# A change to a kernel

A Trainium2 kernel in raw Bass. Each change is traced through the code before it is run; then its result is given, and at the end why.

## The inputs

From the reference program:

~~~python
D_MODEL = 1024
BATCH = 1
SEQ = 512
DEPTH = 2
GRID_W = 64
NUM_MIXERS = 2
HEAD_DIM = 64
MIX_WIDTH = D_MODEL
A_HEADS = MIX_WIDTH // HEAD_DIM
A_WIN_ROWS = 8
A_WIN_COLS = 16
B_Q_HEADS = MIX_WIDTH // HEAD_DIM
B_KV_HEADS = 4
B_QBLK = 128
ROPE_THETA = 10000.0
ROPE_SECTION = HEAD_DIM // 2
PLE_DIM = 256
NORM_EPS = 1e-6
DEPTH_2 = 1
NSA_HEADS = 8
NSA_KV = 2
NSA_REP = NSA_HEADS // NSA_KV
RWKV_HEADS = 8
NSA_WIDTH = NSA_HEADS * HEAD_DIM
RWKV_WIDTH = RWKV_HEADS * HEAD_DIM
MIX_WIDTH_2 = NSA_WIDTH + RWKV_WIDTH
KV_WIDTH = NSA_KV * HEAD_DIM
ROPE_DIM = HEAD_DIM // 4
ROPE_THETA_2 = 500000.0
CMP_BLOCK = 32
CMP_STRIDE = 16
CMP_HIDDEN = 256
SEL_BLOCK = 64
SEL_TOPK = 8
WINDOW = 512
Q_BLOCK = 128
DECAY_RANK = 64
ICLR_RANK = 64
RWKV_SHIFT_WIDTH = 3 * RWKV_WIDTH + DECAY_RANK + ICLR_RANK
IN_SIZES = (NSA_WIDTH, KV_WIDTH, KV_WIDTH, KV_WIDTH, KV_WIDTH, KV_WIDTH, KV_WIDTH,
            3 * NSA_HEADS, NSA_WIDTH, RWKV_SHIFT_WIDTH, RWKV_WIDTH)
RMS_EPS = 1e-6
def setup_inputs(seed=0):
    out = dict(first_inputs(seed))
    for name, value in second_inputs(seed + 1).items():
        if name != "x":
            out[name + "_2"] = value
    return out
def setup_inputs(seed=0):
    import zlib
    import numpy as np
    out = dict(_drawn_inputs(seed))
    spreads = {}
    factors = {'norm_g': 5.456,
     'a_rpb': 6.865,
     'b_q_norm': 8.0,
     'b_k_norm': 8.0,
     'ple_norm_g': 12.869,
     'cmp_pos_k_2': 8.0,
     'cmp_w1_k_2': 3.064,
     'cmp_w2_k_2': 2.768,
     'cmp_pos_v_2': 5.071,
     'decay_up_2': 8.0,
     'k_k_2': 21.249,
     'gn_w_2': 2.815,
     'gn_b_2': 7.459}
    for name, (base, spread) in spreads.items():
        noise = np.random.default_rng([zlib.crc32(name.encode()), seed]).standard_normal(out[name].shape)
        drawn = base * np.exp(spread * noise) if base else spread * noise
        out[name] = __import__('jax').numpy.asarray(drawn.astype(out[name].dtype))
    for name, factor in factors.items():
        out[name] = (out[name] * factor).astype(out[name].dtype)
    return out
~~~

## The kernel

This version passes the check below. Parts that the changes do not touch are left out, as marked.

~~~python
import math
from contextlib import ExitStack
import numpy as np
import concourse.bass as bass
from concourse import mybir
F32 = mybir.dt.float32
F32R = mybir.dt.float32r
BF16 = mybir.dt.bfloat16
I32 = mybir.dt.int32
ALU = mybir.AluOpType
ACT = mybir.ActivationFunctionType
X = mybir.AxisListType.X
P = 128
D = 1024
T = 512
NT = T // P
KB = D // P
HD = 64
GW, GR = 64, 8
# ... lines 20 to 31 left out
    def add(name, a):
        nonlocal n
        a = np.asarray(a, np.float64).reshape(P, -1).astype(np.float32)
        at[name] = (n, a.shape[1])
        n += a.shape[1]
        parts.append(a)
# ... lines 38 to 75 left out
def program(nc, A, out):
    ctx = ExitStack()
    with ctx:
        def sb(name, shape, dt=F32):
            return ctx.enter_context(nc.sbuf_tensor(name, shape, dt))
        second = {}
# ... lines 82 to 104 left out
        scratch = nc.dram_tensor("rpb_rows", [16, 1024], F32, kind="Internal").ap()
# ... lines 106 to 108 left out
        def ap(base, dims, off=0):
            return bass.AP(base.tensor, base.offset + off, [list(base.ap[0])] + [list(d) for d in dims])
        def area(o, n):
            assert o + n <= NARENA
            return arena[:, o:o + n]
# ... lines 114 to 119 left out
        for name, src in (("norm0", A["norm_g"][0:1]), ("norm1", A["norm_g"][1:2]),
                          ("ple0", A["ple_norm_g"][0:1]), ("ple1", A["ple_norm_g"][1:2]),
                          ("norm2", A["norm_g_2"]), ("mu", A["shift_mu_2"]), ("w0", A["decay_w0_2"]),
                          ("a0", A["iclr_a0_2"]), ("kk", A["k_k_2"]), ("ka", A["k_a_2"]), ("rk", A["r_k_2"]),
                          ("gnw", A["gn_w_2"]), ("gnb", A["gn_b_2"]),
                          ("posk", A["cmp_pos_k_2"].rearrange("a b c -> a (b c)")),
# ... lines 126 to 133 left out
        halves, HI, splits = [], {}, []
        def cols(w, a, b):
            return w.rearrange("(k p) n -> p k n", p=P)[:, :, a:b]
        def load(name, src, shape, split=True):
            HI[name] = len(halves)
            if split:
                splits.append(len(halves))
# ... lines 141 to 163 stand in the diff
        for n in range(2):
            load(("Cog", n), cols(w_in2, 1304 + 256 * n, 1560 + 256 * n), (KB, 256))
        load(("R", 6), cols(w_in2, 3352, 3480), (KB, P))
        for n in (2, 3, 0, 1, 4, 5):
            load(("R", n), cols(w_in2, 1816 + 256 * n, 2072 + 256 * n), (KB, 256))
        for n in range(2):
            load(("Rg", n), cols(w_in2, 3480 + 256 * n, 3736 + 256 * n), (KB, 256))
        for part in range(2):
# ... lines 172 to 193 left out
        def W3(name):
            n = HI[name]
            k, m = halves[n][1]
            return parts(high_slot(n)[:, 0:k * m], raw_slot(n)[:, 0:k * m], k)
        filled = sem("filled")
        drained = {"a": sem("drained_by_scalar"), "v": sem("drained_by_vector")}
# ... lines 200 to 219 left out
        def S(name):
            if name not in made:
                made[name] = sem(name)
            return made[name]
        order, slot, J, who, nth, count = [], {}, {}, {}, {}, {"a": 0, "v": 0}
        def take(eng, key):
            eng.wait_ge(filled, J[key] + 1)
            return bank[slot[key]]
        given = {"a": 0, "v": 0}
        def give(ins, key):
            given[who[key]] += 1
            assert nth[key] == given[who[key]], (key, nth[key], given)
            ins.then_inc(drained[who[key]], 1)
        def evacuated(eng, key):
            eng.wait_ge(drained[who[key]], nth[key])
        qT = area(0, 4096).rearrange("p (j t) -> p j t", j=8)
        kT = area(4096, 4096).rearrange("p (j t) -> p j t", j=8)
        va = area(8192, 4096).rearrange("p (i n) -> p i n", i=NT)
        G = area(12288, 4096).rearrange("p (j t) -> p j t", j=8)
        xn = area(16384, 2048).rearrange("p (b d) -> p b d", b=2)
        th = area(18432, 1024).rearrange("p (b d) -> p b d", b=2)
# ... lines 241 to 248 left out
        low = {"norm0": area(21504, 4096), "ple0": area(4096, 4096), "norm1": area(0, 4096), "ple1": area(4096, 4096),
               "norm2": x[:, :, :].rearrange("p i d -> p (i d)")}
        o_high = area(0, 4096)
# ... lines 252 to 259 stand in the diff
        tabq = area(7168, 512).rearrange("p (s n) -> p s n", s=2)
        tabk = area(7680, 512).rearrange("p (s n) -> p s n", s=2)
        gqk = area(27616, 128)
        kB = area(8320, 1024).rearrange("p (i n) -> p i n", i=NT)
# ... lines 264 to 270 stand in the diff
        pB = [area(23552 + 512 * n, 512) for n in range(4)] + [area(16384 + 512 * n, 512) for n in range(4)]
# ... lines 272 to 274 left out
        q2 = area(0, 2048).rearrange("p (i n) -> p i n", i=NT)
        q2r = area(2048, 2048).rearrange("p (i n) -> p i n", i=NT)
# ... lines 277 to 279 left out
        vS = area(12288, 1024).rearrange("p (i b n) -> p i b n", i=NT, b=2)
# ... lines 281 to 291 left out
        kd = area(21184, 2048).rearrange("p (i b n) -> p i b n", i=NT, b=2)
# ... lines 293 to 337 left out
        half_last = {}
        @block.tensor
        def _(pe):
            def begin(key, consumer, apart=False):
                n = len(order)
                if n >= NBANK:
                    evacuated(pe, order[n - NBANK])
                order.append(key)
                if not apart:
                    opened.append(key)
                slot[key], who[key] = n % NBANK, consumer
                return bank[slot[key]]
            opened = []
            def end(ins, key=None):
                key = key or opened.pop(0)
                J[key] = len(J)
                count[who[key]] += 1
                nth[key] = count[who[key]]
                ins.then_inc(filled, 1)
# ... lines 357 to 367 left out
            def turn(tag, i):
                pe.wait_ge(S("xn_" + tag), i + 1)
                for hf in range(2):
                    turn_half(tag, i, hf, xn[:, i % 2, :])
            def need3(name):
                pe.wait_ge(s_wlo, splits.index(HI[name]) + 1)
            def used3(name):
                half_last[HI[name]] = len(J) - 1
            def three(o, left, right, start, stop):
                mm(o, left[0], right[0], start, False)
                mm(o, left[0], right[1], False, False)
                return mm(o, left[1], right[0], False, stop)
            def fm3(key, consumer, name, c0, act, ready=None, read=None):
                b = begin(key, consumer)
                w = W3(name)
                for k in range(KB):
                    if ready:
                        ready(k)
                    ins = three(b[:, :], [v[:, k, c0:c0 + P] for v in w], [v[:, k, :] for v in act], k == 0, k == KB - 1)
                    if read and k % 2 and k < KB - 1:
                        ins.then_inc(S(read), 1)
                end(ins)
            def tm3(key, consumer, w, i, c0, act, nk=KB, ready=None, m=256):
                b = begin(key, consumer)
                for k in range(nk):
                    if ready:
                        ready(k)
# ... lines 395 to 432 stand in the diff
                            b = begin(("pT", l, k), "v")
# ... lines 434 to 436 left out
            def ple(l, after):
# ... lines 438 to 459 stand in the diff
            b = begin("vec", "a")
            end(nc.tensor.transpose(b[:, 0:P], vrow[:, :], ident))
# ... lines 462 to 483 stand in the diff
                    b = [begin(("AS", 4 * j + 2 * hf + e), "v") for e in range(2)]
# ... lines 485 to 518 left out
            def spreadA(j):
# ... lines 520 to 523 left out
                for q, o in ((448, 0), (0, 64)):
# ... lines 525 to 531 stand in the diff
                if 1 <= j < 9:
# ... lines 533 to 535 left out
                    pvA(j - 2)
# ... lines 537 to 552 stand in the diff
                pe.wait_ge(S("B_rope_k"), i + 1)
# ... lines 554 to 603 left out
            act2 = act3("norm2")
            need3("Ckv")
# ... lines 606 to 620 stand in the diff
            pe.wait_ge(S("C_flat"), 2)
            b = begin("hid", "v", apart=True)
# ... lines 623 to 920 left out
            def out_part(half, n, i, pieces=4):
                key = ("CO", half, n, i)
                w = W(("CO", half, n))
                src = (mixA, mixB)[half]
# ... lines 925 to 1042 left out
        def _(act):
# ... lines 1044 to 1047 left out
            for src, n in rows:
                act.dma_start(vrow[c:c + n, :], src).then_inc(s_vrow, 16)
                c += n
            act.dma_start(x[:, 3, :], xin[3 * CT:]).then_inc(s_x[3], 16)
            def copy(o, i, scale=1.0):
                return nc.scalar.activation(o, i, ACT.Copy, scale=scale)
# ... lines 1054 to 1067 left out
            def high(upto):
                while split[0] < len(splits) and splits[split[0]] <= upto:
                    n = splits[split[0]]
                    act.wait_ge(raw_loaded[n % NRAW], 16 * (n // NRAW + 1))
                    if split[0] >= NHI:
                        act.wait_ge(filled, half_last[splits[split[0] - NHI]] + 1)
                    m = halves[n][1][0] * halves[n][1][1]
                    nc.scalar.activation(rounded(high_slot(n)[:, 0:m]), raw_slot(n)[:, 0:m], ACT.Copy).then_inc(s_whi, 1)
                    split[0] += 1
# ... lines 1077 to 1079 left out
                  .then_inc(S("hi_" + tag), 1)
# ... lines 1081 to 1095 stand in the diff
            def loaded(i):
                act.wait_ge(s_x[i], 16)
            for i in range(3):
                loaded(i)
                square("norm0", i, 0)
            key = "vec"
            b = take(act, key)
            give(copy(vec[:, :], b[:, 0:P]), key)
            high_tile("norm0", 0)
            high(0)
            loaded(3)
            square("norm0", 3, 0)
# ... lines 1108 to 1126 stand in the diff
                        j = (2 * n + s) % 8
                        if n < 4:
                            copy(qT[:, j, 0:448], b[:, 64:512], 0.125)
                            give(copy(qT[:, j, 448:512], b[:, 0:64], 0.125), key)
                        else:
                            give(copy(kT[:, j, :], b[:, :]), key)
                else:
                    for s in range(2):
                        k = 2 * (n - 12) + s
                        b = take(act, ("A", n, s))
# ... lines 1137 to 1143 stand in the diff
                    act.wait_ge(S("A_min"), u + 1)
# ... lines 1145 to 1151 left out
            def ptA_copy(j):
                for u in range(4 * j, 4 * j + 3):
                    key = ("AT", u)
                    b = take(act, key)
                    if j >= 2:
                        act.wait_ge(filled, J[("AO_", j - 2)] + 1)
# ... lines 1158 to 1170 left out
            def ple(l, tag, col, after):
                act.wait_ge(s_pp[l], 16)
                nc.scalar.activation(rounded(pw_hi), pw_lo, ACT.Copy).then_inc(S("pw_high"), 1)
# ... lines 1174 to 1183 stand in the diff
                def drain(n, i):
                    key = ("PG", l, n, i)
                    u = 4 * n + i
# ... lines 1187 to 1205 stand in the diff
            ple(0, "AO", 4, square1)
            def drain_B(n, i):
# ... lines 1208 to 1235 stand in the diff
                    b = take(act, key)
                    give(copy(qT[:, 4 * hf:4 * hf + 4, i * P:(i + 1) * P], b[:, :].rearrange("p (j t) -> p j t", j=4)), key)
# ... lines 1238 to 1240 left out
            for s in range(16 + 2):
                if s < 16:
                    for u in range(4 * s, 4 * s + 4):
# ... lines 1244 to 1246 left out
                        if u >= 8:
                            act.wait_ge(filled, J[("BT", u - 8)] + 1)
# ... lines 1249 to 1251 left out
                if 1 <= s < 17:
                    for m in range(4):
                        key = ("BT", 4 * (s - 1) + m)
                        b = take(act, key)
                        if s >= 3:
                            act.wait_ge(filled, J[("BO_", s - 3)] + 1)
# ... lines 1258 to 1279 left out
            def tanhs(keys, name, first=0):
                for k, key in enumerate(keys, first):
# ... lines 1282 to 1284 left out
                    nc.scalar.activation(thC[:, k % 2, :], b[:, :], ACT.Tanh, scale=0.5).then_inc(S(name), 1)
# ... lines 1286 to 1308 stand in the diff
            give(copy(gt[:, :, :], b[:, 0:96].rearrange("p (i n) -> p i n", i=NT)), "bgT")
            b = take(act, "hid")
            nc.scalar.activation(thh, b[:, 0:256], ACT.Tanh, scale=0.5).then_inc(S("C_thh"), 1)
# ... lines 1312 to 1349 left out
            for s in range(NSTEP + 1):
                if s < NSTEP:
                    for m in range(4):
# ... lines 1353 to 1358 left out
                        if u >= 8:
                            act.wait_ge(filled, J[("NT", u - 8)] + 1)
# ... lines 1361 to 1465 left out
        def _(dve):
# ... lines 1467 to 1471 left out
            TT, TS, STT = nc.vector.tensor_tensor, nc.vector.tensor_scalar, nc.vector.scalar_tensor_tensor
# ... lines 1473 to 1516 left out
                TT(rounded(v), v, read_back(tile_of(hTf, tag, i, hf)), ALU.subtract).then_inc(S("lo3_" + tag), 1)
# ... lines 1518 to 1520 left out
            def norm_after(tag, col, last):
                last(0)
                last(1)
                scale_tile(tag, col, 0)
                last(2)
                scale_tile(tag, col, 1)
                gain_tile(tag, 0)
                last(3)
                gain_tile(tag, 1)
                scale_tile(tag, col, 2)
                scale_tile(tag, col, 3)
# ... lines 1532 to 1537 left out
            scale_tile("norm0", 0, 0)
            evacuated(dve, "vec")
            gain_tile("norm0", 0)
            scale_tile("norm0", 0, 1)
            scale_tile("norm0", 0, 2)
            gain_tile("norm0", 1)
            gain_tile("norm0", 2)
            scale_tile("norm0", 0, 3)
            gain_tile("norm0", 3)
# ... lines 1547 to 1557 left out
            def frontA(j):
                for u in range(4 * j, 4 * j + 4):
# ... lines 1560 to 1563 left out
                    if j >= 2:
                        dve.wait_ge(filled, J[("AT", u - 8)] + 1)
# ... lines 1566 to 1579 left out
            def last_copyA(j):
                key = ("AT", 4 * j + 3)
                b = take(dve, key)
                if j >= 2:
                    dve.wait_ge(filled, J[("AO_", j - 2)] + 1)
# ... lines 1585 to 1594 left out
            for j in range(8 + 2):
                if j < 8:
                    frontA(j)
                if 1 <= j < 9:
                    sumsA(j - 1)
# ... lines 1600 to 1643 stand in the diff
            low_tile3("norm1")
# ... lines 1645 to 1647 left out
            for n, (dst, sc) in enumerate(((tabq, 0.125), (tabk, 1.0))):
# ... lines 1649 to 1651 left out
                for hf in range(2):
                    for s in range(2):
                        a = 32 * s + 16 * hf
                        STT(ap(dst[:, 1, :], [(64, 4), (1, 16)], a), ap(tab, [(64, 4), (1, 16)], NT * HD + a), sc,
                            ap(g, [(0, 4), (1, 16)], 32 * s + 16 * (1 - hf)), ALU.mult, ALU.mult)\
# ... lines 1657 to 1673 stand in the diff
                TT(ap(a, [(64, nh), (1, 64)]), v, ap(tabs[:, 0, :], [(0, nh), (1, 64)], 64 * i), ALU.mult)\
                    .then_inc(S("B_rope_t"), 1)
                for hf in range(2):
                    TT(ap(b, [(64, nh), (32, 2), (1, 16)], 16 * hf), ap(src, [(64, nh), (32, 2), (1, 16)], 16 * (1 - hf)),
# ... lines 1678 to 1681 left out
                if last:
                    TT(src, a[:, 0:64 * nh], b[:, 0:64 * nh], ALU.add).then_inc(S("B_rope"), 1)
# ... lines 1684 to 1686 left out
            def gates_B(k):
                key = ("B", 6 + k // 2, k % 2)
                b = take(dve, key)
                dve.wait_ge(S("B_tanh"), k + 1)
# ... lines 1691 to 1757 left out
            for n in range(2):
# ... lines 1759 to 1761 left out
                for g in range(2):
                    for par in range(2):
                        for hi in range(2):
                            src = ap(b[64 * g:64 * g + 64, :], [(2, 8), (16, 31)], 16 * hi + par)
# ... lines 1766 to 1776 left out
            def gatesC(keys, name, dst, first=0):
                for k, key in enumerate(keys, first):
# ... lines 1779 to 1785 stand in the diff
# ... lines 1786 to 1789 left out
                TT(r4[0], part(src, 0), tabs("cos2"), ALU.mult).then_inc(S("C_rt"), 1)
                TT(r4[1], part(src, 8), tabs("sin2"), ALU.mult).then_inc(S("C_rt"), 1)
                TT(r4[2], part(src, 8), tabs("cos2"), ALU.mult).then_inc(S("C_rt"), 1)
                TT(r4[3], part(src, 0), tabs("sin2"), ALU.mult).then_inc(S("C_rt"), 1)
                dve.wait_ge(S("C_rt"), 4 * n + 4)
                TT(part(dst, 0), r4[0], r4[1], ALU.subtract).then_inc(S("C_rope"), 1)
                TT(part(dst, 8), r4[2], r4[3], ALU.add).then_inc(S("C_rope"), 1)
# ... lines 1797 to 1824 left out
            def softmax_c(i):
                if i >= 2:
                    dve.wait_ge(filled, J[("ct", i - 2)] + 1)
# ... lines 1828 to 1957 left out
            def add_half(half, n, i):
# ... lines 1959 to 1964 left out
                xs = x[:, i, 512 * n:512 * n + 512]
# ... lines 1966 to 2105 left out
        def _(pool):
# ... lines 2107 to 2110 left out
            def load_bias(h):
                src = bass.AP(scratch.tensor, h * 1024 + 49, [[1, 16], [64, 8], [1, 512]])
                pool.dma_start(ext[:, h % 2, :], src).then_inc(s_ext[h % 2], 16)
            def lower(n0, n1=None):
                for n in range(n0, (n0 if n1 is None else n1) + 1):
                    if n in splits:
                        pool.wait_ge(s_whi, splits.index(n) + 1)
                        m = halves[n][1][0] * halves[n][1][1]
                        r = raw_slot(n)[:, 0:m]
                        nc.gpsimd.tensor_tensor(rounded(r), r, read_back(high_slot(n)[:, 0:m]), ALU.subtract)\
                            .then_inc(s_wlo, 1)
            def low_half(tag, i, hf, n):
                pool.wait_ge(S("hi_" + tag), n)
                v = tile_of(low[tag], tag, i, hf)
                nc.gpsimd.tensor_tensor(rounded(v), v, read_back(tile_of(hTf, tag, i, hf)), ALU.subtract)\
                    .then_inc(S("lo_" + tag), 1)
# ... lines 2127 to 2157 left out
            lower(2, HI[("A", 12)])
            pool.wait_ge(s_cst, 16)
            mask = C("nbr")
            for h in range(16):
# ... lines 2162 to 2168 stand in the diff
                o = bias[h % 4]
# ... lines 2170 to 2186 left out
            for l in range(2):
# ... lines 2188 to 2190 left out
                src = A["p"][l, 0].rearrange("(r c) d -> c r d", r=GR)
                for i in range(NT):
# ... lines 2193 to 2199 stand in the diff
                else:
# ... lines 2201 to 2223 stand in the diff
                evacuated(pool, ("R", s))
# ... lines 2225 to 2234 left out
        def _(sp):
# ... lines 2236 to 2238 left out
            for n, (src, (k, m)) in enumerate(halves):
# ... lines 2240 to 2242 left out
                if n >= NRAW:
# ... lines 2244 to 2255 stand in the diff
            sp.wait_ge(filled, half_last[HI[("Rg", 1)]] + 1)
# ... lines 2257 to 2286 left out
~~~

## The check

Each version is built for the chip and then run in the instruction-level simulator with its race detector on. The run must end, and the outputs must be finite and agree with the reference within bounds. A version can fail by a data race, a semaphore race, a deadlock, NaN or inf, wrong values, a read of memory that it has not written, or a refusal by the build. The simulator fills memory that was never written with NaN and refuses most reads of bytes that still belong to an earlier tile.

## Change 1, to the kernel above

~~~diff
--- before.py
+++ after.py
@@ -141,23 +141,32 @@
             halves.append((src, shape))
         def half(name, w, n):
             load(name, cols(w, 256 * n, 256 * n + 256), (KB, 256))
-        AORD = list(range(8, 12)) + list(range(8)) + list(range(12, 16))
+        def wide_load(name, w, c):
+            for part in range(2):
+                src = w[512 * part:512 * part + 512, c:c + 512].rearrange("(k p) n -> p k n", p=P)
+                load(name + (part,), src, (4, 512))
+        for n in range(2):
+            wide_load(("Av", n), A["a_w_in"][0], 2048 + 512 * n)
+        AORD = list(range(8)) + list(range(12, 16))
         for n in AORD:
             half(("A", n), A["a_w_in"][0], n)
-        for n in range(4):
-            half(("AO", n), A["a_w_out"][0], n)
-        for n in range(4):
-            half(("PG", 0, n), A["ple_w_gate"][0], n)
-        for n in range(10):
+        for n in range(2):
+            wide_load(("AO", n), A["a_w_out"][0], 512 * n)
+        for n in range(2):
+            wide_load(("PG", 0, n), A["ple_w_gate"][0], 512 * n)
+        for n in range(3):
+            wide_load(("B", n), A["b_w_in"][0], 512 * n)
+        for n in range(6, 10):
             half(("B", n), A["b_w_in"][0], n)
-        for n in range(4):
-            half(("BO", n), A["b_w_out"][0], n)
-        for n in range(4):
-            half(("PG", 1, n), A["ple_w_gate"][1], n)
+        for n in range(2):
+            wide_load(("BO", n), A["b_w_out"][0], 512 * n)
+        for n in range(2):
+            wide_load(("PG", 1, n), A["ple_w_gate"][1], 512 * n)
         w_in2 = A["w_in_2"][0]
-        for name, a, b in (("Ckv", 512, 768), ("Csel", 768, 1024), (("Cq", 0), 0, 256), (("Cq", 1), 256, 512),
-                           ("Cwin", 1024, 1280), ("Cbg", 1280, 1408)):
-            load(name, cols(w_in2, a, b), (KB, b - a))
+        load("Ckv", cols(w_in2, 512, 768), (KB, 256))
+        wide_load(("Csw",), w_in2, 768)
+        wide_load(("Cq",), w_in2, 0)
+        load("Cbg", cols(w_in2, 1280, 1408), (KB, P))
         for n in range(2):
             for name, w in (("W1K", A["cmp_w1_k_2"][0]), ("W1V", A["cmp_w1_v_2"][0])):
                 load((name, n), w[1024 * n:1024 * n + 1024].rearrange("(k p) n -> p k n", p=P), (8, 256), False)
@@ -252,8 +261,8 @@
         p_tm = area(20480, 1024).rearrange("p (i n) -> p i n", i=NT)
         p_T = area(21504, 1024).rearrange("p (k t) -> p k t", k=2)
         p_lo = area(19456, 1024).rearrange("p (k t) -> p k t", k=2)
-        thp = area(22528, 1024).rearrange("p (b d) -> p b d", b=4)
-        tp = area(24576, 512).rearrange("p (b d) -> p b d", b=2)
+        thp = area(22528, 2048).rearrange("p (b d) -> p b d", b=4)
+        tp = area(24576, 1024).rearrange("p (b d) -> p b d", b=2)
         pw_lo, pw_hi = area(8192, 2048), area(10240, 2048)
         kTB = area(4096, 2048).rearrange("p (g t) -> p g t", g=4)
         vB = area(6144, 1024).rearrange("p (i n) -> p i n", i=NT)
@@ -264,7 +273,7 @@
         qB = area(19456, 4096).rearrange("p (i n) -> p i n", i=NT)
         t1B = area(23552, 1024)
         t2B = area(24576, 1024)
-        sqB = area(25600, 512).rearrange("p (b d) -> p b d", b=2)
+        sqB = area(25600, 1024).rearrange("p (b d) -> p b d", b=2)
         tkB = area(9344, 512)
         kD = area(9856, 2048).rearrange("p (i n) -> p i n", i=NT)
         ptB = area(19456, 4096).rearrange("p (b e k t) -> p b e k t", b=2, e=2, k=4)
@@ -395,38 +404,50 @@
                     ins = three(b[:, 0:m], [v[:, k, i * P:(i + 1) * P] for v in act], [v[:, k, c0:c0 + m] for v in w],
                                 k == 0, k == nk - 1)
                 end(ins)
-            def tail(jobs, tag):
-                for i in range(3):
-                    jobs(i)
-                turn(tag, 0)
-                jobs(3)
-                turn(tag, 1)
-            def head(tag, jobs):
-                for i in range(NT):
-                    def ready(k):
-                        if k % 4 == 0 and i < 3:
-                            pe.wait_ge(S("lo_" + tag), 2 * i + k // 4 + 1)
-                        elif k % 4 == 0:
-                            pe.wait_ge(S("lo3_" + tag), k // 4 + 1)
-                    jobs(i, ready)
-                    if i < 2:
-                        turn(tag, i + 2)
+            wide_banks = {}
+            def wide(name, consumer, part, i, act, ready=None):
+                key = name + (i,)
+                if part == 0:
+                    wide_banks[key] = begin(key, consumer, apart=True)
+                b = wide_banks[key]
+                w = W3(name + (part,))
+                for k in range(4):
+                    if ready:
+                        ready(4 * part + k)
+                    ins = three(b[:, :], [v[:, 4 * part + k, i * P:(i + 1) * P] for v in act], [v[:, k, :] for v in w],
+                                part == 0 and k == 0, part == 1 and k == 3)
+                if part:
+                    end(ins, key)
+                elif i == NT - 1:
+                    J[name + ("first part",)] = half_last[HI[name + (0,)]] = len(J)
+                    ins.then_inc(filled, 1)
+            def wide_all(name, consumer, act):
+                for part in range(2):
+                    need3(name + (part,))
+                    for i in range(NT):
+                        wide(name, consumer, part, i, act)
+                used3(name + (1,))
+            def lo_ready(tag, i):
+                def ready(k):
+                    if k % 4 == 0 and i < 3:
+                        pe.wait_ge(S("lo_" + tag), 2 * i + k // 4 + 1)
+                    elif k % 4 == 0:
+                        pe.wait_ge(S("lo3_" + tag), k // 4 + 1)
+                return ready
             def act3(tag):
                 return parts(hTf, low[tag], KB)
             def out_proj(tag, l):
                 act = parts(o_high, hTf, KB)
                 def ready(k):
                     pe.wait_ge(S("o_low"), 8 * l + k + 1)
-                for n in range(4):
-                    need3((tag, n))
-                    def jobs(i):
-                        tm3((tag, n, i), "v", W3((tag, n)), i, 0, act, ready=ready if (n, i) == (0, 0) else None)
-                    if n < 3:
+                for n in range(2):
+                    for part in range(2):
+                        need3((tag, n, part))
                         for i in range(NT):
-                            jobs(i)
-                    else:
-                        tail(jobs, f"ple{l}")
-                    used3((tag, n))
+                            wide((tag, n), "v", part, i, act, ready if (n, i) == (0, 0) else None)
+                            if (n, part) == (1, 1) and i >= 2:
+                                turn(f"ple{l}", i - 2)
+                    used3((tag, n, 1))
                     if n == 0:
                         pe.wait_ge(s_p[l], 16 * NT)
                         for k in range(2):
@@ -438,22 +459,25 @@
                 act = act3(f"ple{l}")
                 pw = parts(pw_hi, pw_lo, 2)
                 pT = tuple(rounded(v[:, :, :]) for v in (p_T, p_lo))
-                for n in range(4):
-                    need3(("PG", l, n))
+                tag = f"ple{l}"
+                for n in range(2):
+                    need3(("PG", l, n, 0))
+                    for i in range(NT):
+                        wide(("PG", l, n), "a", 0, i, act, lo_ready(tag, i) if n == 0 else None)
+                        if n == 0 and i < 2:
+                            turn(tag, i + 2)
+                    need3(("PG", l, n, 1))
                     if n == 0:
                         evacuated(pe, ("pT", l, 1))
                         pe.wait_ge(S("pw_low"), l + 1)
-                    def jobs(i, ready=None):
-                        tm3(("PG", l, n, i), "a", W3(("PG", l, n)), i, 0, act, ready=ready)
-                        tm3(("PP", l, n, i), "v", pw, i, 256 * n, pT, nk=2)
-                    if n == 0:
-                        head(f"ple{l}", jobs)
-                    elif n == 3 and after:
-                        tail(jobs, after)
-                    else:
-                        for i in range(NT):
-                            jobs(i)
-                    used3(("PG", l, n))
+                    for i in range(NT + 1):
+                        if i < NT:
+                            wide(("PG", l, n), "a", 1, i, act, lo_ready(tag, i) if n == 0 else None)
+                        if i:
+                            tm3(("PP", l, n, i - 1), "v", pw, i - 1, 512 * n, pT, nk=2, m=512)
+                        if after and n == 1 and i >= 3:
+                            turn(after, i - 3)
+                    used3(("PG", l, n, 1))
             pe.wait_ge(s_ident, 16)
             pe.wait_ge(S("vrow_zero"), 1)
             pe.wait_ge(s_vrow, 16 * len(rows))
@@ -462,22 +486,21 @@
             for i in range(3):
                 turn("norm0", i)
             act = act3("norm0")
+            for part in range(2):
+                need3(("Av", 0, part))
+                for i in range(NT):
+                    def ready(k):
+                        if k % 4 == 0:
+                            pe.wait_ge(S("lo_norm0"), 2 * i + k // 4 + 1)
+                    wide(("Av", 0), "a", part, i, act, ready)
+                    if (part, i) == (0, 0):
+                        turn("norm0", 3)
+            used3(("Av", 0, 1))
+            wide_all(("Av", 1), "a", act)
             for n in AORD:
                 need3(("A", n))
-                if n == AORD[0]:
-                    for i in range(NT):
-                        def ready(k):
-                            if k % 4 == 0:
-                                pe.wait_ge(S("lo_norm0"), 2 * i + k // 4 + 1)
-                        tm3(("Av", n, i), "a", W3(("A", n)), i, 0, act, ready=ready)
-                        if i == 0:
-                            turn("norm0", 3)
-                elif n in range(8, 12):
-                    for i in range(NT):
-                        tm3(("Av", n, i), "a", W3(("A", n)), i, 0, act)
-                else:
-                    for s in range(2):
-                        fm3(("A", n, s), "a" if n < 8 else "v", ("A", n), s * P, act)
+                for s in range(2):
+                    fm3(("A", n, s), "a" if n < 8 else "v", ("A", n), s * P, act)
                 used3(("A", n))
             def scoresA(j):
                 for hf in range(2):
@@ -525,7 +548,7 @@
                     ins = mm(b[:, q:q + 64], hT[:, j, 3 * P:], ident[:, o:o + 64], True, True)
                 end(ins)
             evacuated(pe, ("A", 7, 1))
-            evacuated(pe, ("Av", 11, 3))
+            evacuated(pe, ("Av", 1, 3))
             for j in range(8 + 2):
                 if j < 8:
                     scoresA(j)
@@ -537,16 +560,19 @@
             out_proj("AO", 0)
             ple(0, "norm1")
             act = act3("norm1")
-            for n in range(10):
+            for part in range(2):
+                need3(("B", 0, part))
+                for i in range(NT):
+                    wide(("B", 0), "a", part, i, act, lo_ready("norm1", i))
+                    if part == 0 and i < 2:
+                        turn("norm1", i + 2)
+            used3(("B", 0, 1))
+            wide_all(("B", 1), "a", act)
+            wide_all(("B", 2), "a", act)
+            for n in range(6, 10):
                 need3(("B", n))
-                if n == 0:
-                    head("norm1", lambda i, ready: tm3(("B", 0, i), "a", W3(("B", 0)), i, 0, act, ready=ready))
-                elif n < 6:
-                    for i in range(NT):
-                        tm3(("B", n, i), "a", W3(("B", n)), i, 0, act)
-                else:
-                    for s in range(2):
-                        fm3(("B", n, s), "v", ("B", n), s * P, act)
+                for s in range(2):
+                    fm3(("B", n, s), "v", ("B", n), s * P, act)
                 used3(("B", n))
             for i in range(NT):
                 pe.wait_ge(S("B_rope"), i + 1)
@@ -606,15 +632,8 @@
             for n in range(2):
                 fm3(("kvc", n), "v", "Ckv", n * P, act2, ready2 if n == 0 else None)
             used3("Ckv")
-            def tokens(name, key):
-                need3(name)
-                for i in range(NT):
-                    tm3((key, i), "a", W3(name), i, 0, act2)
-                used3(name)
-            tokens("Csel", "sel")
-            tokens(("Cq", 0), "q0")
-            tokens(("Cq", 1), "q1")
-            tokens("Cwin", "win")
+            wide_all(("Csw",), "a", act2)
+            wide_all(("Cq",), "a", act2)
             need3("Cbg")
             fm3("bg", "a", "Cbg", 0, act2)
             used3("Cbg")
@@ -1081,15 +1100,11 @@
             def high_tile(tag, i):
                 for hf in range(2):
                     high_half(tag, i, hf)
-            def head(tag, first, drain):
+            def head(tag, second):
                 high_tile(tag, 1)
-                drain(0)
                 high_tile(tag, 2)
-                high(first + 1)
-                drain(1)
+                high(second)
                 high_tile(tag, 3)
-                drain(2)
-                drain(3)
             def high_pair(j):
                 nc.scalar.activation(rounded(o_high[:, T * j:T * j + T]), hT[:, j, :], ACT.Copy)\
                     .then_inc(S("o_high"), 1)
@@ -1108,19 +1123,21 @@
             def drain_v(n, i):
                 key = ("Av", n, i)
                 b = take(act, key)
-                give(copy(va[:, i, 256 * (n - 8):256 * (n - 7)], b[:, 0:256]), key)
+                give(copy(va[:, i, 512 * n:512 * n + 512], b[:, :]), key)
             high_tile("norm0", 1)
             high_tile("norm0", 2)
             high(1)
             high_tile("norm0", 3)
+            high(HI[("Av", 1, 0)])
             for i in range(NT):
-                drain_v(AORD[0], i)
-            for n in AORD[1:]:
+                drain_v(0, i)
+            high(HI[("Av", 1, 1)])
+            high(HI[("Av", 1, 1)] + 1)
+            for i in range(NT):
+                drain_v(1, i)
+            for n in AORD:
                 high(HI[("A", n)] + 1)
-                if n in range(8, 12):
-                    for i in range(NT):
-                        drain_v(n, i)
-                elif n < 8:
+                if n < 8:
                     for s in range(2):
                         key = ("A", n, s)
                         b = take(act, key)
@@ -1137,7 +1154,7 @@
                         if k >= 2:
                             act.wait_ge(drained["v"], nth[("A", 12 + (k - 2) // 2, (k - 2) % 2)])
                         nc.scalar.activation(th[:, k % 2, :], b[:, :], ACT.Tanh, scale=0.5).then_inc(S("A_tanh"), 1)
-            high(HI[("AO", 1)])
+            high(HI[("AO", 0, 1)])
             def expA(j):
                 for u in range(4 * j, 4 * j + 4):
                     evacuated(act, ("AS", u))
@@ -1174,10 +1191,10 @@
                 for k in range(2):
                     b = take(act, ("pT", l, k))
                     nc.scalar.activation(rounded(p_T[:, k, :]), b[:, :], ACT.Copy).then_inc(S("p_high"), 1)
-                for n in (1, 2, 3):
-                    high(HI[(tag, n)] + 1)
+                for upto in ((tag, 1, 0), (tag, 1, 1), ("PG", l, 0, 0)):
+                    high(HI[upto])
                 for i in range(NT):
-                    evacuated(act, (tag, 3, i))
+                    evacuated(act, (tag, 1, i))
                     if i == 3:
                         high_tile(f"ple{l}", 0)
                     square(f"ple{l}", i, col)
@@ -1187,19 +1204,22 @@
                     b = take(act, key)
                     if u >= 4:
                         act.wait_ge(drained["v"], nth[("PP", l, (u - 4) // 4, (u - 4) % 4)])
-                    give(nc.scalar.activation(thp[:, u % 4, :], b[:, 0:256], ACT.Tanh, scale=0.5), key)
-                head(f"ple{l}", HI[("PG", l, 0)], lambda i: drain(0, i))
-                for n in (1, 2, 3):
-                    high(HI[("PG", l, n)] + 1)
-                    for i in range(NT):
-                        drain(n, i)
-                        if n == 3 and i >= 1:
-                            after(i - 1)
+                    give(nc.scalar.activation(thp[:, u % 4, :], b[:, :], ACT.Tanh, scale=0.5), key)
+                head(f"ple{l}", HI[("PG", l, 0, 1)])
+                high(HI[("PG", l, 1, 0)])
+                for i in range(NT):
+                    drain(0, i)
+                high(HI[("PG", l, 1, 1)])
+                high(HI[("PG", l, 1, 1)] + 1)
+                for i in range(NT):
+                    drain(1, i)
+                    if i >= 1:
+                        after(i - 1)
                 if l == 0:
                     high_tile("norm1", 0)
                 after(NT - 1)
             def finished(l, i):
-                act.wait_ge(S("x_ple"), 16 * l + 12 + i + 1)
+                act.wait_ge(S("x_ple"), 8 * l + 4 + i + 1)
             def square1(i):
                 finished(0, i)
                 square("norm1", i, 8)
@@ -1208,28 +1228,30 @@
                 key = ("B", n, i)
                 b = take(act, key)
                 u = 4 * n + i
-                if n < 5:
-                    if u >= 2:
-                        act.wait_ge(S("B_sq_read"), u - 1)
-                    nc.scalar.activation(sqB[:, u % 2, :], b[:, 0:256], ACT.Square).then_inc(S("B_sq"), 1)
-                if n < 4:
-                    give(copy(qB[:, i, 256 * n:256 * n + 256], b[:, 0:256]), key)
+                w = 512 if n < 2 else 256
+                if u >= 2:
+                    act.wait_ge(S("B_sq_read"), u - 1)
+                nc.scalar.activation(sqB[:, u % 2, 0:w], b[:, 0:w], ACT.Square).then_inc(S("B_sq"), 1)
+                if n < 2:
+                    give(copy(qB[:, i, 512 * n:512 * n + 512], b[:, :]), key)
                 else:
-                    give(copy((kB if n == 4 else vB)[:, i, :], b[:, 0:256]), key)
-            head("norm1", HI[("B", 0)], lambda i: drain_B(0, i))
-            for n in range(1, 10):
+                    copy(kB[:, i, :], b[:, 0:256])
+                    give(copy(vB[:, i, :], b[:, 256:512]), key)
+            head("norm1", HI[("B", 0, 1)])
+            for n in range(3):
+                high(HI[("B", n, 1)] + 1)
+                for i in range(NT):
+                    drain_B(n, i)
+                high(HI[("B", n, 1)] + 2)
+            for n in range(6, 10):
                 high(HI[("B", n)] + 1)
-                if n < 6:
-                    for i in range(NT):
-                        drain_B(n, i)
-                else:
-                    for s in range(2):
-                        k = 2 * (n - 6) + s
-                        b = take(act, ("B", n, s))
-                        if k >= 2:
-                            act.wait_ge(drained["v"], nth[("B", 6 + (k - 2) // 2, (k - 2) % 2)])
-                        nc.scalar.activation(th[:, k % 2, :], b[:, :], ACT.Tanh, scale=0.5).then_inc(S("B_tanh"), 1)
-            high(HI[("BO", 1)])
+                for s in range(2):
+                    k = 2 * (n - 6) + s
+                    b = take(act, ("B", n, s))
+                    if k >= 2:
+                        act.wait_ge(drained["v"], nth[("B", 6 + (k - 2) // 2, (k - 2) % 2)])
+                    nc.scalar.activation(th[:, k % 2, :], b[:, :], ACT.Tanh, scale=0.5).then_inc(S("B_tanh"), 1)
+            high(HI[("BO", 0, 1)])
             for i in range(NT):
                 for hf in range(2):
                     key = ("BqT", i, hf)
@@ -1286,23 +1308,23 @@
             for hf in range(2):
                 for i in range(NT):
                     high_half("norm2", i, hf)
-            high(HI["Csel"])
-            def keys_values(n, key):
-                for i in range(NT):
-                    b = take(act, (key, i))
-                    copy(ap(kd[:, i, n, :], [(P, 2), (64, 2), (1, 64)]), ap(b[:, 0:P], [(64, 2), (0, 2), (1, 64)]))
-                    give(copy(vS[:, i, n, :], b[:, P:256]), (key, i))
+            high(HI[("Csw", 0)])
+            high(HI[("Csw", 1)])
             high(HI[("Cq", 0)])
-            keys_values(0, "sel")
-            for n in range(2):
-                high(HI[("Cq", n)] + 1)
-                for i in range(NT):
-                    key = (f"q{n}", i)
-                    b = take(act, key)
-                    copy(q2[:, i, 256 * n:256 * n + 256], b[:, 0:256])
-                    give(copy(q2r[:, i, 256 * n:256 * n + 256], b[:, 0:256]), key)
+            for i in range(NT):
+                key = ("Csw", i)
+                b = take(act, key)
+                for n in range(2):
+                    copy(ap(kd[:, i, n, :], [(P, 2), (64, 2), (1, 64)]),
+                         ap(b[:, 256 * n:256 * n + P], [(64, 2), (0, 2), (1, 64)]))
+                give(copy(vS[:, i, :, :], ap(b[:, :], [(256, 2), (1, P)], P)), key)
+            high(HI[("Cq", 1)])
             high(HI["Cbg"])
-            keys_values(1, "win")
+            for i in range(NT):
+                key = ("Cq", i)
+                b = take(act, key)
+                copy(q2[:, i, :], b[:, :])
+                give(copy(q2r[:, i, :], b[:, :]), key)
             b = take(act, "bg")
             give(nc.scalar.activation(thC[0:24, 0, :], b[0:24, :], ACT.Tanh, scale=0.5), "bg")
             b = take(act, "bgT")
@@ -1600,44 +1622,36 @@
                     last_copyA(j - 1)
                 if j >= 2:
                     outA(j - 2)
-            def add_proj(tag, n, i, w):
+            def add_proj(tag, n, i):
                 key = (tag, n, i)
                 b = take(dve, key)
-                xs = x[:, i, w * n:w * n + w]
-                give(TT(xs, xs, b[:, 0:w], ALU.add), key)
+                xs = x[:, i, 512 * n:512 * n + 512]
+                give(TT(xs, xs, b[:, :], ALU.add), key)
                 evacuated(dve, key)
             def ple(l, tag, col, after):
                 for i in range(NT):
-                    add_proj(tag, 0, i, 256)
+                    add_proj(tag, 0, i)
                 for k in range(2):
                     key = ("pT", l, k)
                     b = take(dve, key)
                     dve.wait_ge(S("p_high"), 2 * l + k + 1)
                     give(TT(rounded(p_lo[:, k, :]), b[:, :], read_back(p_T[:, k, :]), ALU.subtract), key)
-                for n in (1, 2):
-                    for i in range(NT):
-                        add_proj(tag, n, i, 256)
-                norm_after(f"ple{l}", col, lambda i: add_proj(tag, 3, i, 256))
+                norm_after(f"ple{l}", col, lambda i: add_proj(tag, 1, i))
                 def add(n, i):
                     key = ("PP", l, n, i)
                     u = 4 * n + i
                     b = take(dve, key)
                     evacuated(dve, ("PG", l, n, i))
-                    give(STT(tp[:, u % 2, :], thp[:, u % 4, :], 1.0, b[:, 0:256], ALU.add, ALU.mult), key)
+                    give(STT(tp[:, u % 2, :], thp[:, u % 4, :], 1.0, b[:, :], ALU.add, ALU.mult), key)
                     evacuated(dve, key)
-                    xs = x[:, i, 256 * n:256 * n + 256]
+                    xs = x[:, i, 512 * n:512 * n + 512]
                     STT(xs, tp[:, u % 2, :], 0.5, xs, ALU.mult, ALU.add).then_inc(S("x_ple"), 1)
-                add(0, 0)
                 gain_tile(f"ple{l}", 2)
-                add(0, 1)
                 gain_tile(f"ple{l}", 3)
                 low_tile3(f"ple{l}")
-                add(0, 2)
-                add(0, 3)
-                for n in (1, 2):
-                    for i in range(NT):
-                        add(n, i)
-                after(lambda i: add(3, i))
+                for i in range(NT):
+                    add(0, i)
+                after(lambda i: add(1, i))
             ple(0, "AO", 4, lambda last: norm_after("norm1", 8, last))
             gain_tile("norm1", 2)
             gain_tile("norm1", 3)
@@ -1657,17 +1671,18 @@
                             .then_inc(S("B_tab"), 1)
             dve.wait_ge(S("B_tab"), 8)
             ssq = stat[:, 160:240].rearrange("p (i h) -> p i h", i=NT)
-            for n in range(5):
+            for n in range(3):
+                m = 8 if n < 2 else 4
                 for i in range(NT):
                     u = 4 * n + i
                     dve.wait_ge(S("B_sq"), u + 1)
-                    nc.vector.tensor_reduce(ssq[:, i, 4 * n:4 * n + 4],
-                                            sqB[:, u % 2, :].rearrange("p (h d) -> p h d", d=64), X, ALU.add)\
+                    nc.vector.tensor_reduce(ssq[:, i, 8 * n:8 * n + m],
+                                            sqB[:, u % 2, 0:64 * m].rearrange("p (h d) -> p h d", d=64), X, ALU.add)\
                         .then_inc(S("B_sq_read"), 1)
-            dve.wait_ge(S("B_sq_read"), 20)
+            dve.wait_ge(S("B_sq_read"), 12)
             link(TS(stat[:, 160:240], stat[:, 160:240], 1.0 / HD, EPS, ALU.mult, ALU.add))
             rsqrt(stat[:, 240:320], stat[:, 160:240], stat[:, 320:400])
-            evacuated(dve, ("B", 4, 3))
+            evacuated(dve, ("B", 2, 3))
             def rope(src, nh, col, tabs, i, a, b, last):
                 v = ap(src, [(64, nh), (1, 64)])
                 link(TT(v, v, ap(stat[:, col:col + nh], [(1, nh), (0, 64)]), ALU.mult))
@@ -1779,7 +1794,7 @@
                     b = take(dve, key)
                     dve.wait_ge(S(name), k + 1)
                     give(STT(dst[:, k, :], thC[:, k % 2, :], 1.0, b[:, :], ALU.add, ALU.mult), key)
-            evacuated(dve, ("win", NT - 1))
+            evacuated(dve, ("Cq", NT - 1))
             for n, (src, dst) in enumerate(((q2, q2r), (kd, kd))):
                 src, dst = src[:, 0], dst[:, 0]
                 def part(v, o):
@@ -2162,7 +2177,7 @@
                 if h == 2:
                     lower(HI[("A", 12)] + 1)
                 if h == 4:
-                    lower(HI[("A", 12)] + 2, HI[("AO", 0)])
+                    lower(HI[("A", 12)] + 2, HI[("AO", 0, 0)])
                 pool.wait_ge(s_ext[h % 2], 16 * (h // 2 + 1))
                 if h >= 4:
                     evacuated(pool, ("AS", 4 * (h // 2 - 2) + 2 + h % 2))
@@ -2193,7 +2208,7 @@
                     pool.dma_start(p_tm[:, i, :], src[CT * i:CT * i + CT]).then_inc(s_p[l], 16)
                 low_pair(l, 7)
                 if l == 0:
-                    lower(HI[("AO", 1)])
+                    lower(HI[("AO", 0, 1)])
                     for n, name in enumerate(("b_q_norm", "b_k_norm")):
                         pool.dma_start(gqk[:, 64 * n:64 * n + 64], bass.AP(A[name].tensor, 0, [[0, P], [1, 64]]))\
                             .then_inc(S("gqk_loaded"), 16)
@@ -2201,23 +2216,23 @@
                     pool.dma_start(gb[:, :], bass.AP(A["final_norm_g"].tensor, 0, [[0, P], [1, D]]))\
                         .then_inc(s_gb[0], 16)
                 low_embedding(l)
-                a = HI[("AO" if l == 0 else "BO", 2)]
-                lower(a, HI[("PG", l, 0)])
+                a = HI[("AO" if l == 0 else "BO", 1, 0)]
+                lower(a, HI[("PG", l, 0, 0)])
                 low_tiles(f"ple{l}")
                 if l == 0:
-                    lower(HI[("PG", 0, 1)], HI[("B", 0)])
+                    lower(HI[("PG", 0, 0, 1)], HI[("B", 0, 0)])
                     low_tiles("norm1")
-                    lower(HI[("B", 1)], HI[("BO", 1)])
+                    lower(HI[("B", 0, 1)], HI[("BO", 0, 1)])
                 else:
-                    lower(HI[("PG", 1, 1)], HI["Ckv"])
+                    lower(HI[("PG", 1, 0, 1)], HI["Ckv"])
                     for hf, i in ((0, 0), (0, 3), (1, 0)):
                         low_half("norm2", i, hf, 4 * hf + i + 1)
-                    lower(HI["Csel"])
+                    lower(HI[("Csw", 0)])
             nc.gpsimd.memset(kcz[:, :, :, :], 0.0).then_inc(S("C_clear"), 1)
             nc.gpsimd.memset(vcz[:, :, :, :], 0.0).then_inc(S("C_clear"), 1)
-            lower(HI[("Cq", 0)])
+            lower(HI[("Csw", 1)])
             nc.gpsimd.memset(kz[:, :, :, :, :], 0.0).then_inc(S("C_clear"), 1)
-            lower(HI[("Cq", 1)], HI[("R", 2)])
+            lower(HI[("Cq", 0)], HI[("R", 2)])
             for m, s in enumerate(RORD):
                 if s % 2 == 0 and s != 12:
                     lower(HI[("R", s // 2)] + 1)
@@ -2244,12 +2259,12 @@
                     sp.wait_ge(filled, half_last[n - NRAW] + 1)
                 dst = raw_slot(n)[:, 0:k * m].rearrange("p (k m) -> p k m", k=k)
                 sp.dma_start(dst, src).then_inc(raw_loaded[n % NRAW], 16)
-                if n == HI[("Cq", 1)]:
+                if n == HI[("Cq", 0)]:
                     for i in range(NT):
                         sp.wait_ge(S("x_fin"), i + 1)
                         sp.dma_start(x_kept[i], x[:, i, :]).then_inc(s_kept[i // 2], 16)
                 for l, tag in enumerate(("AO", "BO")):
-                    if n == HI[(tag, 3)]:
+                    if n == HI[(tag, 1, 1)]:
                         evacuated(sp, (tag + "_", (7, 15)[l]))
                         sp.dma_start(pw_lo.rearrange("p (k m) -> p k m", k=2), cols(A["ple_w_proj"][l], 0, D))\
                             .then_inc(s_pp[l], 16)
~~~

### Trace

1. The diff, hunk by hunk.
 - Loads: the (8,256) halves for Av, AO, PG, B q/k/v, BO, Csel+Cwin and Cq become pairs of (4,512) halves.
 - Arena: `thp` is now 22528..24576, `tp` 24576..25600, `sqB` 25600..26624.
 - PE: `wide` keeps four banks open over two parts; `tail` and `head` go; `out_proj`, `ple`, Av, B and C are rewritten.
 - ScalarE: the `high` schedule, `drain_v`, `drain`, `drain_B` and the C copies. `finished` becomes `8 * l + 4 + i + 1`.
 - VectorE: `add_proj`, `add`, the `ssq` loop and two `evacuated` keys.
 - Pool and SP: `lower` bounds and DMA trigger names.

2. Half indices. Av gives 4 halves and A gives 12, 16 as before. AO has 4, PG 4, B 6+4, BO 4, and C has Ckv, Csw 2, Cq 2, Cbg = 6. Every group keeps its count, so `HI[("A", 12)]` stays 12 and `HI[("Cq", 0)]` equals the old `HI[("Cq", 1)]`. Slot size is 4*512 = 2048 = 8*256, so the raw and high slots fit. The Pool ranges stay contiguous: `AO(1,0)..PG(0,0)`, `PG(0,1)..B(0,0)`, `B(0,1)..BO(0,1)`, then BO(1,0)..PG, ..Ckv, Csw0, Csw1, Cq0... No half is skipped, so `s_wlo` still counts in order.

3. Weight rows. Part p holds rows 512p + 128k, and `wide` uses `4 * part + k` of the activation. Start is at part 0, k 0, and stop at part 1, k 3. Is a partial sum lost while other banks are used? The Trainium skill's PSUM page says a first matmul clears the bits of its own bank only. Each open tile has its own slot from `n % NBANK`, and an open key cannot be recycled, since `begin` needs its `nth`. N is 512 fp32, one bank exactly.

4. `filled` counting. At part 0, i = 3, `J[...] = half_last[...] = len(J)` evaluates `len(J)` first and pairs it with one increment. Later ends number from there, so `take` waits on the right value. `apart=True` keeps wide keys out of `opened`, so a transpose's `end` pops its own key.

5. Consumer order against `nth`. In `out_proj` n=1, part 1, ends go 0, 1, 2, turn 0, 3, turn 1. `norm_after` gives last 0, 1, 2, gain 0, last 3, gain 1, which matches if turns go to VectorE. In `ple` n=1: PP0, PP1, PP2 + turn 0 at i=3, then PP3 + turn 1 at i=4; the same VectorE order. ScalarE drains Av, PG, B, Csw and Cq in end order.

6. Does `high` deadlock? NHI is in omitted lines; two is the tightest value the old schedule suggests. `high(2)` needs half 0, the first part of Av0, which needs low tile 3; `high_tile("norm0", 3)` precedes it. `high(4)` needs Av1's first part, whose banks need Av0 drained; those drains precede. In ple, `high(PG(0,1))` needs AO(1,1), marked at turn 1, already met. `high(PG(1,0))` needs PG(0,0) part 0 with tile 3's lo3, and `high_tile` 3 is earlier. `high(PG(1,1))` needs PP(0,3), and the PG(0,*) drains precede it. `high(B(0,0))` needs PG(1,0) part 0, whose banks are those drains or transposes. In B, n=1, `high(B(2,0))` needs B1 part 0, after B0's drains. `high(Cbg)` needs Cq part 0, whose banks are recycled from norm2 turns and kvc at eight banks. No cycle appears.

7. Banks at eight, ple l=0, counting AO as 0–3, pT 4–5, AO1 6–9, turns 10–13, PG0 and turns 14–21. PP(0,0) is 22 and needs 14, PG(0,0), drained by ScalarE, which is already past `high(PG(1,0))`. Turn 1 of norm1 is 36–37 and needs 28–29, PG(1,2..3). Drain (1,3) comes after `after(1)`, which needs `x_ple` 6, i.e. PP(1,1) only. That closes.

8. `x_ple`: 8 increments per layer; tile i's second add is count 8l+5+i. `finished` waits exactly that. `sqB` has 12 uses; ScalarE waits `u - 1` before reusing a slot and VectorE ends at 12. `ssq` columns are 0..8, 8..16, 16..20.

9. Is `hTf` overwritten while it is still read? Gain 0 of ple follows turn 0, which follows `wide` i=2; remaining part-1 work reads tile 3's columns. Gain 1 follows turn 1, after i=3. For norm1, turn 0 follows `wide` i=3, so PG reads are over.

10. Arena growth. `qB[3]` (22528..23552) overlaps `thp`; ScalarE has passed `finished(0, 3)`, after the last read. `kd` overlaps it too, but norm2 depends on those adds. `t2B` shares `tp`, and both have the same writer engine, which waits for its own later work (`B_tab` at 8) before it writes `t2B`. `thp` slot reuse waits for PP u-4 drained. Other owners of 23552..24576, 25088..25600 and 26112..26624 in the left-out parts of lines 241–251 and 272–291 are not shown.

11. Columns. B n=2 holds k at 0:256 and v at 256:512; squares take 0:256. Csw from 768 has sel k at 0, v at 128, win k at 256, v at 384. The kd source `256 * n` and vS source `P + 256 * n` agree. PSUM reads stay on ScalarE and VectorE.

12. In C, the Pool memset of `kz` still sits after the `lower` with the same half index, so ScalarE's same wait orders it. Hidden uses of old keys such as `("B", 5, 3)` cannot be checked.

13. Forecast: a pass. The riskiest new access is the norm1 or ple gain into `hTf` during the split accumulation, closed by the turn sitting after that tile's part-1 matmuls. What remains is unseen arena owners and hidden keys.

Verdict before the run: it passes the check (chance of passing: 80 in 100).

### Result

The version passed the check. It also gave the right result on a Trainium2 chip.

## Why change 1 passed

A near version deadlocked:

~~~text
DeadlockException: Deadlock detected!
simulate(): machine quiescent with 21 timeline(s) still parked — deadlock:
  core 0 I-10207: parked on SemWait { wait: SyncWait { sync_type: semaphore, id: 185, ant_name: Some("ss_norm1"), wait_mode: sem_ge_imm, wait_value: Some(1), wait_reg: None }, receive_overhead_ns: 7 }
  core 0 I-12545: parked on SemWait { wait: SyncWait { sync_type: semaphore, id: 186, ant_name: Some("hi_norm1"), wait_mode: sem_ge_imm, wait_value: Some(1), wait_reg: None }, receive_overhead_ns: 35 }
[cut]
~~~

From that version to this one:

~~~diff
--- before.py
+++ after.py
@@ -1220,5 +1220,5 @@
                 after(NT - 1)
             def finished(l, i):
-                act.wait_ge(S("x_ple"), 16 * l + 12 + i + 1)
+                act.wait_ge(S("x_ple"), 8 * l + 4 + i + 1)
             def square1(i):
                 finished(0, i)
~~~

The easiest place to break was a producer count that shrank while its waiter kept the old arithmetic. PLE adds used to be four column blocks by four tiles, 16 increments of `x_ple` per layer. Now `add(n, i)` runs for n in 0, 1, so layer 0 gives 8 in all: 1 to 4 for the first half, 5 to 8 for the second. The row `x[:, i, :]` is complete at 4 + i + 1, which `8 * l + 4 + i + 1` waits for exactly.

The near version kept `16 * l + 12 + i + 1`. Its first wait is for 13, above anything layer 0 can produce, and layer 1 lies behind it. `square1(0)` therefore never reaches `square("norm1", 0, 8)`. That fits the message: one timeline is parked on `ss_norm1` at 1, likely VectorE's norm of tile 0, and another on `hi_norm1` at 1, likely Pool's low part, since `high_tile("norm1", 0)` comes later on ScalarE.

The rule is from the code: a `wait_ge` value must be reachable from the increments that can run before it, and must cover the last write or read that it guards.

The split accumulation holds because each open tile keeps its own bank. The Trainium skill's PSUM page says that a first matmul clears only its own bank over the quadrants it writes.

The trace in hindsight. The forecast was right. Step 8 decided it: eight increments per layer, and tile i's second add is number 8l+5+i, which is what `finished` waits for. Step 7 also used it correctly: `after(1)` needs 6. The recounts of halves, banks 22, 36 and 37, the 12 uses of `sqB`, and the `ssq` columns agree with the code. Step 9, and step 13 after it, name the wrong writer of `hTf`, though the order that they conclude holds.

Step 6 guessed NHI as two and step 7 took NBANK as eight; neither value is printed. Step 9 and the last step take gain as writing `hTf`. The body of `gain_tile` is left out, but `low_half` subtracts `hTf` from the tile of `low[tag]` and `act3` takes `hTf` as the high part, so gain fills `low[tag]` and ScalarE's `high_half` fills `hTf`. The reads of the old `hTf` are still over in time: `high_tile(f"ple{l}", 0)` follows `evacuated(act, (tag, 1, 3))`, and `high_tile("norm1", 0)` follows `drain(1, 3)`. The pass leaves no failure in this run from the unseen arena owners of step 10 or the hidden keys of step 12.

To carry over. When a change makes fewer, wider pieces, recount each semaphore's increments per layer and recompute every wait on it, including the layer stride and the offset of the last piece.
